# A change to a kernel

A Trainium2 kernel in raw Bass. Each change is traced through the code before it is run; then its result is given, and at the end why.

## The inputs

From the reference program:

~~~python
D_MODEL = 1024
BATCH = 1
SEQ = 512
DEPTH = 1
MLSTM_HEADS = 4
MLSTM_HEAD_DIM = D_MODEL // 8
MLSTM_WIDTH = MLSTM_HEADS * MLSTM_HEAD_DIM
HGRN_HEADS = 4
HGRN_HEAD_DIM = D_MODEL // 8
HGRN_WIDTH = HGRN_HEADS * HGRN_HEAD_DIM
MIX_WIDTH = MLSTM_WIDTH + HGRN_WIDTH
CONV_WIDTH = 4
MLSTM_CHUNK = 64
HGRN_CHUNK = 16
D_FF = ((8 * D_MODEL // 3 + 255) // 256) * 256
FFN_RESIDUAL_WEIGHT = 0.5
EPS = 1e-6
N_MOD = 9
M_NEG = -1e30
PROJ_SPLITS = [MLSTM_WIDTH, MLSTM_WIDTH, MLSTM_WIDTH, MLSTM_WIDTH, 2 * MLSTM_HEADS,
               HGRN_WIDTH, HGRN_WIDTH, HGRN_WIDTH, HGRN_WIDTH]
PROJ_WIDTH = sum(PROJ_SPLITS)
PROJ_IDX = list(np.cumsum(PROJ_SPLITS)[:-1])
DEPTH_2 = 2
GRID_W = 64
N_MIXERS = 2
NA_HEADS = 16
NA_HEAD_DIM = D_MODEL // NA_HEADS
NA_KH = 8
NA_KW = 16
DA_HEADS = 8
DA_HEAD_DIM = D_MODEL // (2 * DA_HEADS)
Q_BLOCK = 128
T5_BUCKETS = 32
T5_MAX_DIST = 128
D_FF_2 = 2816
CONV_WIDTH_2 = 3
PLE_DIM = 256
N_NORMS = 5
N_A_LAYERS = (DEPTH_2 + 1) // 2
def setup_inputs(seed=0):
    out = dict(first_inputs(seed))
    for name, value in second_inputs(seed + 1).items():
        if name != "x":
            out[name + "_2"] = value
    return out
def setup_inputs(seed=0):
    import zlib
    import numpy as np
    out = dict(_drawn_inputs(seed))
    spreads = {}
    factors = {'ffn1_pre_g': 4.535,
     'ffn1_post_g': 5.387,
     'mlstm_conv_b': 37.939,
     'hgrn_norm_g': 13.445,
     'ffn2_pre_g': 4.961,
     'ffn2_post_g': 6.058,
     't5_table_2': 8.0,
     'ffn_conv_b_2': 3.868,
     'mlstm_norm_g': 4.097,
     'da_subln_g_2': 7.377,
     'hgrn_lb_logits': 3.153}
    for name, (base, spread) in spreads.items():
        noise = np.random.default_rng([zlib.crc32(name.encode()), seed]).standard_normal(out[name].shape)
        drawn = base * np.exp(spread * noise) if base else spread * noise
        out[name] = __import__('jax').numpy.asarray(drawn.astype(out[name].dtype))
    for name, factor in factors.items():
        out[name] = (out[name] * factor).astype(out[name].dtype)
    return out
~~~

## The kernel

This version passes the check below. Parts that the changes do not touch are left out, as marked.

~~~python
from contextlib import ExitStack
import numpy as np
import concourse.bass as bass
from concourse import mybir
F32 = mybir.dt.float32
F32R = mybir.dt.float32r
U8 = mybir.dt.uint8
ALU = mybir.AluOpType
ACT = mybir.ActivationFunctionType
P = 128
D = 1024
S = 512
KT = D // P
F = 2816
FT = F // P
UC = 256
UNIT = KT * UC
J = F // UC
TT = S // P
NH = 4
# ... lines 21 to 41 left out
DEFER = (6, 8, 10, 11, 13, 15)
# ... lines 43 to 49 left out
        self.eng, self.sem, self.n = eng, sem, 0
# ... lines 51 to 58 left out
def build(nc, A, out):
    ctx = ExitStack()
    with ctx:
        def sb(name, shape, dt=F32, where=ctx):
            return where.enter_context(nc.sbuf_tensor(name, shape, dt))
        def sem(name):
            return ctx.enter_context(nc.semaphore(name))
# ... lines 66 to 68 left out
        with ExitStack() as c:
            yo_ffn = sb("yo_ffn", [P, KT, S], F32, c)
        with ExitStack() as c:
            ada_y = sb("ada_y", [P, 2, UNIT], F32, c)
        with ExitStack() as c:
            yo_att = sb("yo_att", [P, KT, S], F32, c)
        yh = sb("yh", [P, KT, S], F32R)
        with ExitStack() as c:
            p32 = sb("p32", [P, 2, S], F32, c)
            ph = sb("ph", [P, 2, S], F32R, c)
            pl = sb("pl", [P, 2, S], F32R, c)
        with ExitStack() as c:
            levels = sb("levels", [P, 2, S], F32, c)
            onehot = sb("onehot", [32, BIAS_ROW], F32, c)
            t5rows = sb("t5rows", [8, BIAS_ROW], F32, c)
        yl = sb("yl", [P, KT, S], F32R)
        coef = sb("coef", [P, 6, KT])
        lbc = sb("lbc", [P, 4, NH])
        raw = sb("raw", [P, 2, UNIT])
        wh = sb("wh", [P, 4, KT, P], F32R)
        wl = sb("wl", [P, 4, KT, P], F32R)
# ... lines 90 to 99 left out
        lev = sb("lev", [P, 8, P], U8)
# ... lines 101 to 114 left out
        with ExitStack() as c:
            hidh = sb("hidh", [P, FT, S], F32R, c)
            hidl = sb("hidl", [P, FT, S], F32R, c)
        with ExitStack() as c:
            ada_z = sb("ada_z", [P, 11, UNIT], F32, c)
        with ExitStack() as c:
            mqk = sb("mqk", [P, 2 * NH, S], F32, c)
            mv = sb("mv", [P, TT, S], F32, c)
            mo = sb("mo", [P, NH, S], F32, c)
            hq = sb("hq", [P, NH, S], F32, c)
            hk = sb("hk", [P, NH, S], F32, c)
            hf = sb("hf", [P, NH, S], F32, c)
            hv = sb("hv", [P, TT, S], F32, c)
            hg = sb("hg", [P, NH, S], F32, c)
            att = sb("att", [P, 4, S], F32, c)
# ... lines 130 to 157 left out
        with ExitStack() as c:
            pproj = sb("pproj", [P, KT, S], F32, c)
            gh = sb("gh", [P, KT, S], F32R, c)
            gl = sb("gl", [P, KT, S], F32R, c)
        G = [ctx.enter_context(nc.psum_tensor(f"G{i}", [P, S], F32)) for i in range(4)]
        X = [ctx.enter_context(nc.psum_tensor(f"X{i}", [P, S], F32)) for i in range(4)]
        loaded = [sem("loaded0"), sem("loaded1")]
        hi = sem("hi")
        lo = sem("lo")
        done = sem("done")
        gfree = [sem(f"gfree{i}") for i in range(8)]
# ... lines 169 to 203 left out
        yh_ready = sem("yh_ready")
        y_ready = sem("y_ready")
# ... lines 206 to 228 left out
        nd_mm = sem("nd_mm")
        mt_mm = sem("mt_mm")
# ... lines 231 to 242 left out
        o_ready = sem("o_ready")
# ... lines 244 to 269 left out
        p_in = sem("p_in")
        ph_ready = sem("ph_ready")
# ... lines 272 to 277 stand in the diff
        W = {n: A[n][0] for n in ("ffn1_w_gate", "ffn1_w_up", "ffn1_w_down", "w_in", "w_out", "ffn2_w_gate",
                                  "ffn2_w_up", "ffn2_w_down", "na_w_qkv_2", "na_w_o_2", "da_w_qkv_2", "da_w_o_2")}
        def cols(w, c0, n=UC):
            return w[:, bass.ds(c0, n)].rearrange("(k p) n -> p k n", p=P)
        PS = G + X
        units = []
        UB = {}
        BB = {}
        TB = {}
        BANK = []
        ORD = []
        def phase(name, n_units, tiles, banks=None):
            UB[name], BB[name], TB[name] = len(units), 2 * len(units), len(BANK)
            units.extend([(name, i) for i in range(n_units)])
            for i in range(tiles):
                b = banks[i % len(banks)] if banks else (BANK[-1] + 1) % 4 if BANK else 0
                ORD.append(BANK.count(b))
                BANK.append(b)
        N_FFN_U = 2 * J + 4 * len(CHUNKS)
# ... lines 297 to 310 stand in the diff
        GATE = [lambda c: cols(W["ffn1_w_gate"], c), lambda c: cols(W["ffn2_w_gate"], c),
                lambda c: cols(A["ffn_w_in_2"][0], c), lambda c: cols(A["ffn_w_in_2"][1], c)]
        UP = [lambda c: cols(W["ffn1_w_up"], c), lambda c: cols(W["ffn2_w_up"], c),
              lambda c: cols(A["ffn_w_in_2"][0], c + F), lambda c: cols(A["ffn_w_in_2"][1], c + F)]
        DOWN = [W["ffn1_w_down"], W["ffn2_w_down"], A["ffn_w_out_2"][0], A["ffn_w_out_2"][1]]
        MIX = (("hf", 0), ("hq", 0), ("hi", 0), ("q", 0), ("v", 0), ("k", 0), ("if", 0), ("hf", 1), ("hq", 1),
# ... lines 317 to 320 left out
        QKV = [(kind, g) for g in range(4) for kind in range(3)]
# ... lines 322 to 330 left out
        for z, (kind, x) in enumerate(HEADS):
# ... lines 332 to 347 left out
            return [(BB["mix"] + b, *MIX[b // 2], b % 2, mix_tile(b // 2, b % 2)) for b in ended]
# ... lines 349 to 355 left out
        def unit_dma(n):
            name, i = units[n]
            slot = raw[:, n % 2, :]
            full = slot.rearrange("p (k n) -> p k n", n=UC)
# ... lines 360 to 370 left out
            if name == "mixo":
                return full, cols(W["w_out"], i * UC)
            layer = int(name[-1])
            if name.startswith("qkv"):
# ... lines 375 to 398 stand in the diff
                return ada_y[:, i // 4, :]
# ... lines 400 to 402 left out
        def evicted(eng, g):
            eng.wait_ge(gfree[BANK[g]], ORD[g] + 1)
        def all_evicted(eng, end):
            for b in range(4):
                eng.wait_ge(gfree[b], BANK[:end].count(b))
        def bank_free(eng, g):
            if ORD[g]:
                eng.wait_ge(gfree[BANK[g]], ORD[g])
# ... lines 411 to 433 left out
        def qk_place(x):
            i, r = divmod(x, 6)
            tile, lower = (aq, oh) if r < 2 else (ak, ol)
            n = 2 * i + r % 2
            return tile[:, n, :], qkh[:, 4 * (r // 2) + 2 * (i % 2) + r % 2, :], lower[:, n, :]
        def da_v(x):
# ... lines 440 to 445 stand in the diff
            return R[:, :] if x < 2 * NH else B2[:, 0, 0:S]
        WIN = ((0, 192, 0), (64, 256, 192), (192, 256, 192), (320, 192, 448))
# ... lines 448 to 462 left out
        rows_dram = nc.dram_tensor("t5_rows", (8, BIAS_ROW), F32, kind="Internal").ap()
# ... lines 464 to 469 stand in the diff
            ada = A["ada_w"][0].rearrange("(k p) n -> p k n", p=P)
            def load_ahead(i):
                sp.dma_start(ada_place(i).rearrange("p (k n) -> p k n", n=UC), ada[:, :, i * UC:(i + 1) * UC])\
                    .then_inc(ada_in[i], 16)
            def load(n):
                if n >= 2:
                    sp.wait_ge(lo, 2 * (n - 2) + 2)
                if units[n] == ("mix", GATE_UNIT):
                    full = raw[:, n % 2, :].rearrange("p (k n) -> p k n", n=UC)
# ... lines 479 to 484 stand in the diff
            load(1)
# ... lines 486 to 492 left out
            sp.wait_ge(row_mm, 2)
            load_ahead(10)
            sp.wait_ge(msum_ready, ADA_FIRST)
            load_ahead(12)
# ... lines 497 to 507 stand in the diff
                sp.dma_start(out.rearrange("(k p) t -> p k t", p=P)[:, k, :], h[:, k, :]).then_inc(out_sem, 16)
            sp.wait_ge(out_sem, 16 * KT)
        @block.gpsimd
        def _(pool):
# ... lines 512 to 525 left out
            def na_bands():
                pool.wait_ge(rpb_skew_out, 128)
                pool.wait_ge(done, BB["qkv0"])
                for p in range(8):
                    if p >= 2:
                        pool.wait_ge(nbias_ready, p - 1)
                    for m in range(2):
                        src = bass.AP(skew_dram.tensor, skew_dram.offset + (2 * p + m) * 16 * 8 * 480 + 7 * 32,
                                      [[8 * 480, 16], [480 - 32, 8], [1, UC]])
                        pool.dma_start(nhank[:, p % 2, m, :], src).then_inc(nhank_in[p % 2], 16)
                    if p % 2:
                        na_v(p // 2)
            def da_bands():
                pool.wait_ge(rows_skew_out, 16)
                pool.wait_ge(done, BB["qkv1"])
                for x in range(8):
                    if x >= 2:
                        pool.wait_ge(da_m, 8 * (x - 1))
# ... lines 544 to 549 stand in the diff
            for i in range(16, 36):
                if i > 16:
                    pool.wait_ge(msum_ready, ADA_SEQ.index(i - 1) + 1)
                pool.dma_start(ada_c.rearrange("p (k n) -> p k n", n=UC), ada[:, :, i * UC:(i + 1) * UC])\
# ... lines 554 to 560 left out
            for e, norm in enumerate(NORMS):
                if e == 2:
                    pool.wait_ge(rpb_out, 256)
                    for i in range(8):
                        pool.dma_start(skew_dram[:, i, :], rpb_dram.rearrange("h q r c -> (h q) (r c)"))\
                            .then_inc(rpb_skew_out, 16)
# ... lines 567 to 578 stand in the diff
                    da_bands()
        @block.scalar
        def _(act):
            st = Steps(act, act_sem)
            act.dma_start(vec[:, 0:NVEC], A["vecs"]).then_inc(vec_in, 16)
            act.dma_start(small[:, 0:8], A["small"]).then_inc(vec_in, 16)
            for k in range(KT):
                act.dma_start(h[:, k, :], A["xT"][k * P:(k + 1) * P, :]).then_inc(x_in[k], 16)
            act.dma_start(cst[:, :], A["consts"]).then_inc(consts_in, 16)
            act.wait_ge(vec_in, 32)
            nc.scalar.activation(silc[:, 0:KT], vec[:, VOFF["c"]:VOFF["c"] + KT], ACT.Silu).then_inc(setup_act, 1)
            def setup_loads():
                act.wait_ge(done, BB["ffn0"] + GU)
                act.dma_start(levels[:, :, :], A["levels"].rearrange("p (a s) -> p a s", a=2)).then_inc(setup_in, 16)
                act.dma_start(onehot[:, :], A["onehot"]).then_inc(setup_in, 16)
# ... lines 594 to 600 stand in the diff
                act.wait_ge(setup_pe, 3)
                nc.scalar.activation(lamc[:, 0:2], X[0][:, 0:2], ACT.Exp).then_inc(setup_act, 1)
                for i in range(2):
                    st.step(nc.scalar.activation(t5rows[:, i * S:(i + 1) * S], X[2 + i][0:8, :], ACT.Copy, scale=-1.0))
                st.wait()
                act.dma_start(rows_dram, t5rows[:, :]).then_inc(rows_out, 16)
            def split_hi(hh):
                if hh >= NB:
                    return
                n = hh // 2
# ... lines 611 to 622 stand in the diff
                    act.wait_ge(sq_acc, n - 1)
                nc.scalar.activation(C2[:, n % 2, :], src, ACT.Square, scale=1.0 / 32.0).then_inc(sq_ready, 1)
# ... lines 625 to 632 left out
            def root(e):
# ... lines 634 to 639 left out
                    act.wait_ge(ms_ready, POST[e])
                    of = ms[:, :]
# ... lines 642 to 650 stand in the diff
                        act.wait_ge(y_ready, n - 1)
                    st.do(nc.scalar.activation(B2[:, k % 2, 0:S], A2[:, k % 2, :], ACT.Identity,
                                               scale=scale[:, k:k + 1], bias=bias[:, k:k + 1]))
                    nc.scalar.activation(yh[:, k, :], B2[:, k % 2, 0:S], ACT.Copy).then_inc(yh_ready, 1)
# ... lines 655 to 660 left out
            def out_tile(e, k, b, g, yo):
                act.wait_ge(done, b + 1)
                square(e, k, PS[BANK[g]][:, :])
                nc.scalar.activation(yo[:, k, :], PS[BANK[g]][:, :], ACT.Identity, scale=post_scale(e)[:, k:k + 1])\
                    .then_inc(gfree[BANK[g]], 1)
# ... lines 666 to 672 left out
            def turn(n):
# ... lines 674 to 677 left out
                nc.scalar.activation(x, C2[:, 0, :], ACT.Copy).then_inc(h_turned, 1)
            def ffn(f, e):
                b0, g0, conv, hb = BB[f"ffn{f}"], TB[f"ffn{f}"], f >= 2, FT * f
                for j in range(J):
                    for i in range(2):
                        b, g = b0 + 4 * j + i, g0 + 4 * j + i
                        split_hi(b + 4)
                        act.wait_ge(done, b + 1)
                        if not conv:
# ... lines 687 to 691 left out
                            nc.scalar.activation(to, of, ACT.Silu).then_inc(gfree[BANK[g]], 1)
                    for i in range(2):
# ... lines 694 to 697 left out
                        if conv:
# ... lines 699 to 701 left out
                            bias = vec[:, VOFF["fconv_b"] + FT * (f - 2):VOFF["fconv_b"] + FT * (f - 1)]
# ... lines 703 to 708 stand in the diff
                log_and_exp()
# ... lines 710 to 713 left out
                for s in range(12):
                    for t in range(2):
# ... lines 716 to 726 stand in the diff
                            out_tile(e, 2 * q + t, b, g0 + GU + 2 * q + t, yo_ffn)
                root(e)
                split_hi(b0 + GU + 24 + 3)
            def product(name, e, yo):
                for b in range(8):
# ... lines 732 to 739 stand in the diff
                act.wait_ge(ho_ready, x + 1)
# ... lines 741 to 749 left out
            def head_hi(x, to):
                act.wait_ge(ho2_ready, x + 1)
                nc.scalar.activation(to, A2[:, x % 2, :], ACT.Copy).then_inc(o_hi, 1)
            def mix():
                b0 = BB["mix"]
                def token_rows(dst, half, t, g):
                    to = dst[:, 2 * t:2 * t + 2, half * UC:(half + 1) * UC]
                    nc.scalar.activation(to, PS[BANK[g]][:, :].rearrange("p (a c) -> p a c", a=2), ACT.Copy)\
                        .then_inc(gfree[BANK[g]], 1)
                def log_f(t):
                    act.wait_ge(fg_ready, t + 1)
                    nc.scalar.activation(hf[:, t, :], hf[:, t, :], ACT.Ln).then_inc(ln_ready, 1)
# ... lines 762 to 767 left out
                def block(b, kind, half, t, g):
                    if kind in "qk":
                        act.wait_ge(done, b + 1)
# ... lines 771 to 778 left out
                    act.wait_ge(done, b + 1)
                    if kind in ("v", "hi"):
                        token_rows(mv if kind == "v" else hv, half, t, g)
                        if t:
                            split_hi(b + 3)
# ... lines 784 to 789 stand in the diff
                        if kind == "hg":
                            act.wait_ge(sc_mm, 2 * TT)
                        to = {"hf": hk, "hq": hq}[kind][:, c, :] if kind != "hg" else silu_hg(c)
                        nc.scalar.activation(to, bank[:, :], ACT.Copy).then_inc(gfree[BANK[g]], 1)
# ... lines 794 to 929 left out
            def qk_upper(x):
# ... lines 931 to 933 left out
                tile, upper, _ = qk_place(x)
# ... lines 935 to 986 left out
            def attend_da(e):
# ... lines 988 to 996 left out
                for t in range(34):
# ... lines 998 to 1008 left out
                    if q == 3 and x:
# ... lines 1010 to 1019 stand in the diff
                else:
                    act.wait_ge(ms_ready, POST[e])
                nc.scalar.activation(by_column(B2[:, t % 2, 0:S]), columns_of(h[:, t, :]), ACT.Copy).then_inc(h_back, 1)
            def gate(layer, e):
# ... lines 1024 to 1074 left out
            for layer in range(2):
# ... lines 1076 to 1081 left out
                    y_of_h(e + 2, k, H_BASE[e + 1], yh)
# ... lines 1083 to 1093 stand in the diff
        def _(dve):
            st = Steps(dve, dve_sem)
# ... lines 1096 to 1099 left out
            def setup_one():
                st.do(nc.vector.tensor_tensor(lbc[:, 0, :], lbv[:, 0:4], lbv[:, 4:8], ALU.max))
                st.step(nc.vector.tensor_tensor(lbv[:, 0:4], lbv[:, 0:4], lbc[:, 0, :], ALU.subtract))
                nc.vector.tensor_tensor(lbv[:, 4:8], lbv[:, 4:8], lbc[:, 0, :], ALU.subtract).then_inc(setup_dve, 1)
# ... lines 1104 to 1152 left out
            def split_lo(hh):
                if hh >= NB:
                    return
                dve.wait_ge(hi, hh + 1)
                src, place = half_parts(hh)
                nc.vector.tensor_tensor(place(wl), src, f32(place(wh)), ALU.subtract).then_inc(lo, 1)
# ... lines 1159 to 1185 left out
            def low_of_h(e, k, hi_part, dst):
                dve.wait_ge(yh_ready, KT * PRE[e] + k + 1)
                to, of, upper = dst[:, k, :], h[:, k, :], f32(hi_part[:, k, :])
# ... lines 1189 to 1238 left out
            def post(e, yo, hh=None, behind=None):
                root(e)
                upper, lower = (gh, gl) if e + 1 in (10, 15) else (yh, yl)
                def times_root(k):
                    st.step(nc.vector.tensor_tensor(yo[:, k, :], yo[:, k, :], R[:, :], ALU.mult))
                def add_h(k):
                    st.wait()
                    nc.vector.tensor_tensor(h[:, k, :], h[:, k, :], yo[:, k, :], ALU.add).then_inc(h_ready, 1)
                times_root(0)
                for k in range(KT):
                    add_h(k)
                    if k + 1 < KT:
                        times_root(k + 1)
                    low_of_h(e + 1, k, upper, lower)
                    if k == 0 and hh is not None:
                        split_lo(hh)
                split_lo(behind)
                join_sums(e)
            def ffn(f, e):
                b0, g0, conv, hb = BB[f"ffn{f}"], TB[f"ffn{f}"], f >= 2, FT * f
# ... lines 1259 to 1268 left out
                for j in range(J):
                    for i in range(2):
# ... lines 1271 to 1273 left out
                        if conv:
                            n = FT * (f - 2) + 2 * j + i
                            dve.wait_ge(done, b + 1)
                            nc.vector.tensor_tensor(B2[:, i, step:S + step], PS[BANK[g]][:, :], R[:, :], ALU.mult)\
                                .then_inc(gfree[BANK[g]], 1)
# ... lines 1279 to 1295 left out
                    for i in range(2):
                        b, g = b0 + 4 * j + 2 + i, g0 + 4 * j + 2 + i
                        split_lo(b + 4)
                        dve.wait_ge(done, b + 1)
                        if conv:
                            dve.wait_ge(sg_ready, FT * (f - 2) + 2 * j + i + 1)
                        else:
                            evicted(dve, g0 + 4 * j + i)
                        hid, up = A2[:, i, :], PS[BANK[g]][:, :]
                        if f == 1:
                            hid, up = columns_of(hid), by_column(up)
                        nc.vector.tensor_tensor(hid, hid, up, ALU.mult).then_inc(gfree[BANK[g]], 1)
                        dve.wait_ge(hidh_ready, hb + 2 * j + i + 1)
                        nc.vector.tensor_tensor(hidl[:, 2 * j + i, :], A2[:, i, :], f32(hidh[:, 2 * j + i, :]),
                                                ALU.subtract).then_inc(hid_ready, 1)
                        if f == 0 and j < 10 and (i == 0 or j < 4):
                            weigh(seq)
# ... lines 1313 to 1323 left out
                for s in range(12):
                    for t in range(2):
                        if not (s == 11 and t == 1):
                            split_lo(b0 + GU + 2 * s + t + 4)
                        if f == 0 and s == 6 and t == 1:
# ... lines 1329 to 1338 stand in the diff
                    .then_inc(ho2_ready, 1)
            def head_lo(x, upper, lower):
                dve.wait_ge(o_hi, x + 9)
                nc.vector.tensor_tensor(lower, A2[:, x % 2, :], f32(upper), ALU.subtract).then_inc(o_ready, 1)
# ... lines 1343 to 1346 left out
            def mix():
# ... lines 1348 to 1353 left out
                def conv(b, n, g):
# ... lines 1355 to 1360 left out
                    nc.vector.scalar_tensor_tensor(mqk[:, n, 3:S], bank[:, 0:S - 3], w[:, 0:1], mqk[:, n, 3:S],
                                                   ALU.mult, ALU.add).then_inc(gfree[BANK[g]], 1)
                def block(b, kind, half, t, g):
                    if kind in "qk":
                        conv(b, 2 * half + t + (NH if kind == "k" else 0), g)
                    if kind == "mo":
                        dve.wait_ge(done, b + 1)
# ... lines 1368 to 1388 left out
                def level_sub(x, i):
                    half = 1 << (i - 1)
                    nb = S // (2 * half)
                    src = B2[:, 0 if i <= 7 else 1, 0:S].rearrange("p (b w) -> p b w", w=2 * half)
# ... lines 1393 to 1407 left out
                def level_copy(x, i):
# ... lines 1409 to 1417 left out
                    elif i <= 7:
                        def upper(ap):
# ... lines 1420 to 1440 left out
                def weight_scores(z, x, j):
# ... lines 1442 to 1444 left out
                    if j == 0:
                        dve.wait_ge(nd_mm, z)
                    nc.vector.scalar_tensor_tensor(att[:, j, P * j:S], X[2 + n % 2][:, 0:w], DH ** -0.5,
                                                   C2[:, n % 2, 0:w], ALU.mult, ALU.mult).then_inc(s_ready, 1)
                def finish(z, kind, x, f):
                    o = A2[:, z % 2, :]
                    if kind == "H":
                        if f == 0:
                            level_copy(x, LEVELS)
                        elif f == 1:
# ... lines 1455 to 1460 stand in the diff
                            dve.wait_ge(nd_mm, z + 1)
                            nc.vector.tensor_copy(o, G[2][:, :]).then_inc(ho_ready, 1)
                            dve.wait_ge(em_ready, x + 1)
                            dve.wait_ge(mt_mm, x + 1)
# ... lines 1465 to 1492 left out
                def gate_o(s):
# ... lines 1494 to 1498 left out
                    o, gate = (mo, hf[:, x, :]) if kind == "M" else (hg, silu_hg(x))
# ... lines 1500 to 1712 left out
            def gate(layer, e):
# ... lines 1714 to 1719 stand in the diff
                        dve.wait_ge(h_back, t + 1)
# ... lines 1721 to 1725 left out
                for t in range(KT):
                    g = g0 + t
                    dve.wait_ge(done, b0 + t + 1)
# ... lines 1729 to 1731 left out
                    nc.vector.tensor_tensor(to, of, by, ALU.mult).then_inc(gfree[BANK[g]], 1)
# ... lines 1733 to 1770 left out
            for layer in range(2):
# ... lines 1772 to 1774 left out
                    attend_da(e)
# ... lines 1776 to 1783 stand in the diff
        def _(pe):
# ... lines 1785 to 1824 left out
            def passes(bank, w_h, w_l, xh, xl, first, last, swap=False):
                for i, (w, x) in enumerate(((w_h, xh), (w_l, xh), (w_h, xl))):
                    a, b = (x, w) if swap else (w, x)
                    ins = nc.tensor.matmul(bank, a, b, start=first and i == 0, stop=last and i == 2)
                return ins
            def gemm(b, g, xh, xl, k0=0, kn=KT, k_all=KT, middle=None, at=None):
                s = b % 4
                pe.wait_ge(lo, b + 1)
# ... lines 1833 to 1839 left out
                ins.then_inc(done, 1)
            def opening(b, g, e, count, xh, xl, before=None):
                rounds = KT if count < 4 else KT - 2
                for k in range(rounds):
                    if before is not None:
                        before(k)
                    pe.wait_ge(yh_ready, KT * PRE[e] + k + 1)
                    for i in range(count):
                        if k == 0:
                            pe.wait_ge(lo, b + i + 1)
                            bank_free(pe, g + i)
                        s = (b + i) % 4
                        nc.tensor.matmul(PS[BANK[g + i]][:, :], wh[:, s, k, :], xh[:, k, :], start=k == 0, stop=False)
                        nc.tensor.matmul(PS[BANK[g + i]][:, :], wl[:, s, k, :], xh[:, k, :], start=False, stop=False)
                    pe.wait_ge(y_ready, KT * PRE[e] + k + 1)
                    for i in range(count):
# ... lines 1856 to 1862 stand in the diff
                        s = (b + i) % 4
                        for k in (KT - 2, KT - 1):
                            ins = passes(PS[BANK[g + i]][:, :], wh[:, s, k, :], wl[:, s, k, :], xh[:, k, :],
                                         xl[:, k, :], False, k == KT - 1)
                        ins.then_inc(done, 1)
# ... lines 1868 to 1870 left out
            def token_major_steps(b, g, t, xh, xl):
                n = b // 2
                s = 2 * (n % 2)
                pe.wait_ge(lo, 2 * n + 2)
# ... lines 1875 to 1883 left out
                ins.then_inc(done, 1)
# ... lines 1885 to 1908 left out
                        .then_inc(sq_acc, 1)
# ... lines 1910 to 1915 stand in the diff
                first = 3 if e in DEFER else 4
                opening(b0, g0, e, first, yh, yl, ada_pair if f == 0 else None)
                for x in range(first, GU):
# ... lines 1919 to 1934 left out
            def product(name, e, o_count, xh, xl, first=0):
                pe.wait_ge(o_ready, o_count)
# ... lines 1937 to 1980 left out
                yield from output_steps("mixo", 0, lambda n: o_tile(*O_ORDER[n]), moh, mol,
                                        lambda: pe.wait_ge(s_ready, TT * NH))
            def mix():
                b0, g0 = BB["mix"], TB["mix"]
# ... lines 1985 to 2146 left out
            def na_scores(s):
# ... lines 2148 to 2156 left out
                for i in range(2):
                    qt = 2 * u + i
                    k0, w, _ = WIN[qt]
# ... lines 2160 to 2248 left out
            def attend_da(e):
# ... lines 2250 to 2254 left out
                for t in range(34):
                    x, q = divmod(t, 4)
                    before, behind = da_steps(t)
# ... lines 2258 to 2271 left out
                for _ in side:
# ... lines 2273 to 2295 stand in the diff
                    ada_rows(5 + k // 2)
# ... lines 2297 to 2299 left out
            stat_each(0)
# ... lines 2301 to 2309 stand in the diff
                if layer == 0:
# ... lines 2311 to 2385 left out
~~~

## The check

Each version is built for the chip and then run in the instruction-level simulator with its race detector on. The run must end, and the outputs must be finite and agree with the reference within bounds. A version can fail by a data race, a semaphore race, a deadlock, NaN or inf, wrong values, a read of memory that it has not written, or a refusal by the build. The simulator fills memory that was never written with NaN and refuses most reads of bytes that still belong to an earlier tile.

## Change 1, to the kernel above

~~~diff
--- before.py
+++ after.py
@@ -272,6 +272,12 @@
         pl_ready = sem("pl_ready")
         pg_ready = sem("pg_ready")
         proj_mm = sem("proj_mm")
+        lev_ready = sem("lev_ready")
+        pw_in = sem("pw_in")
+        pw_hi = sem("pw_hi")
+        pw_lo = sem("pw_lo")
+        proj_out = sem("proj_out")
+        pproj_in = sem("pproj_in")
         dve_sem = sem("dve_steps")
         act_sem = sem("act_steps")
         out_sem = sem("out_sem")
@@ -297,14 +303,15 @@
         N_FFN_T = 4 * J + 8
         GU = 4 * J
         phase("ffn0", N_FFN_U, N_FFN_T)
+        phase("proj0", 0, 8, (0, 1, 2, 3))
         phase("mix", 17, 33, (0, 1, 2, 3) + 14 * (0, 1) + (0,))
         phase("mixo", 4, 8, (1, 0, 6, 7, 2, 3, 1, 0))
+        phase("proj1", 0, 8, (2, 3, 1, 0))
         phase("ffn1", N_FFN_U, N_FFN_T)
         for layer in range(2):
             phase(f"qkv{layer}", 12, 24, (0, 1, 2, 3) + 10 * (0, 1))
             phase(f"ao{layer}", 4, 8, (0, 1, 4, 5, 2, 3, 0, 1))
             phase(f"ffn{2 + layer}", N_FFN_U, N_FFN_T)
-            phase(f"proj{layer}", 1, 8, (2, 3))
             phase(f"gate{layer}", 4, 8, (0, 1, 2, 3))
         NU = len(units)
         NB = 2 * NU
@@ -375,24 +382,19 @@
                 return full, cols(W[("na", "da")[layer] + "_w_qkv_2"], QKV[i][0] * D + QKV[i][1] * UC)
             if name.startswith("ao"):
                 return full, cols(W[("na", "da")[layer] + "_w_o_2"], i * UC)
-            if name.startswith("gate"):
-                return full, cols(A["ple_w_gate_2"][layer], i * UC)
-            return slot.rearrange("p (k n) -> p k n", n=D), cols(A["ple_w_proj_2"][layer], 0, D)
+            return full, cols(A["ple_w_gate_2"][layer], i * UC)
         def half_parts(hh):
             n, t = divmod(hh, 2)
             name, i = units[n]
             s = hh % 4
             full = raw[:, n % 2, :].rearrange("p (k n) -> p k n", n=UC)
-            if name.startswith("proj"):
-                return raw[:, n % 2, t * D:(t + 1) * D], lambda w: w[:, s, :, :].rearrange("p k c -> p (k c)")
             if name == "mix" and i == GATE_UNIT and t:
                 return full[:, 0:1, 0:4], lambda w: w[:, s, 0:1, 0:4]
             kn = CHUNKS[(i - 2 * J) % 3][1] if name.startswith("ffn") and i >= 2 * J else KT
             return full[:, 0:kn, t * P:(t + 1) * P], lambda w: w[:, s, 0:kn, :]
         def half_free(hh):
             name, i = units[hh // 2]
-            both = name.startswith("proj") or (name.startswith("qkv") and QKV[i][0] == 2) or \
-                (name == "mix" and MIX[i][0] in ("v", "hi"))
+            both = (name.startswith("qkv") and QKV[i][0] == 2) or (name == "mix" and MIX[i][0] in ("v", "hi"))
             return (hh | 1) + 1 if both else hh + 1
         def ada_place(i):
             if i in (0, 4):
@@ -440,6 +442,13 @@
             return x % 4 * P
         def f32(ap):
             return ap.bitcast(F32)
+        def flat(ap):
+            return ap.rearrange("p a s -> p (a s)")
+        PW = ((flat(mqk[:, 4:8, :]), flat(hidh[:, 0:4, :]), flat(hidl[:, 0:4, :])),
+              (flat(att[:, :, :]), flat(hidl[:, 10:14, :]), flat(hidl[:, 18:22, :])))
+        HALVES = (slice(0, D), slice(D, 2 * D))
+        def pp(layer, t):
+            return (mo, hg)[t // 4][:, t % 4, :] if layer == 0 else (mv, mo)[t // 4][:, t % 4, :]
         def head_bank(x):
             return X[0] if x < 2 * NH else G[3]
         def head_root(x):
@@ -464,6 +473,7 @@
         rows_skew = nc.dram_tensor("t5_skew", (8, P, BIAS_ROW), F32, kind="Internal").ap()
         skew_dram = nc.dram_tensor("rpb_skew", (16 * 16, 8, 15 * 32), F32, kind="Internal").ap()
         rpb_dram = nc.dram_tensor("rpb_rows", (16, 16, 15, 32), F32, kind="Internal").ap()
+        proj_dram = nc.dram_tensor("proj_rows", (2, P, KT, S), F32, kind="Internal").ap()
         block = ctx.enter_context(nc.Block())
         @block.sync
         def _(sp):
@@ -479,6 +489,15 @@
                     sp.dma_start(full[:, :, 32:36], cols(W["w_in"], MIX_COL["if"] + 4, 4)).then_inc(fcols_in, 16)
                 dst, src = unit_dma(n)
                 sp.dma_start(dst, src).then_inc(loaded[n % 2], 16)
+            def load_p(layer):
+                sp.dma_start(p32[:, :, :], A["pT"][layer].rearrange("(k p) t -> p k t", p=P)).then_inc(p_in, 16)
+            def load_pw(layer):
+                sp.dma_start(PW[layer][0].rearrange("p (k n) -> p k n", n=D), cols(A["ple_w_proj_2"][layer], 0, D))\
+                    .then_inc(pw_in, 16)
+            def store_proj(layer):
+                for t in range(KT):
+                    evicted(sp, TB[f"proj{layer}"] + t)
+                    sp.dma_start(proj_dram[layer, :, t, :], pp(layer, t)).then_inc(proj_out, 16)
             for i in (0, 4):
                 load_ahead(i)
             load(0)
@@ -497,11 +516,27 @@
             sp.wait_ge(row_mm, 3)
             load_ahead(14)
             for n in range(4, NU):
+                if n == UB["ffn0"] + 2 * J + 10:
+                    sp.wait_ge(lev_ready, 1)
+                    load_p(0)
+                if n == UB["mixo"]:
+                    sp.wait_ge(pl_ready, 1)
+                    load_p(1)
+                if n == UB["mix"] + 1:
+                    sp.wait_ge(done, BB["ffn0"] + GU + 20)
+                    load_pw(0)
+                if n == UB["ffn1"]:
+                    sp.wait_ge(nd_mm, 8)
+                    load_pw(1)
+                if n == UB["mix"] + 4:
+                    store_proj(0)
+                if n == UB["ffn1"] + 4:
+                    store_proj(1)
                 for layer in range(2):
-                    if n == UB[f"ffn{2 + layer}"] + 2 * J + 4:
-                        sp.wait_ge(done, BB[f"ffn{2 + layer}"] + GU)
-                        sp.dma_start(p32[:, :, :], A["pT"][layer].rearrange("(k p) t -> p k t", p=P))\
-                            .then_inc(p_in, 16)
+                    if n == UB[f"gate{layer}"] + 1:
+                        sp.wait_ge(done, BB[f"ffn{2 + layer}"] + GU + 20)
+                        sp.wait_ge(proj_out, 16 * KT * (layer + 1))
+                        sp.dma_start(pproj[:, :, :], proj_dram[layer]).then_inc(pproj_in, 16)
                 load(n)
             for k in range(KT):
                 sp.wait_ge(h_ready, H_END - KT + k + 1)
@@ -544,6 +579,19 @@
                     src = bass.AP(rows_skew.tensor, rows_skew.offset + x * P * BIAS_ROW + P - 1,
                                   [[BIAS_ROW - 1, P], [1, NAB]])
                     pool.dma_start(dbias[:, x % 2, :], src).then_inc(dbias_in[x % 2], 16)
+            def p_lower(layer):
+                pool.wait_ge(ph_ready, layer + 1)
+                if layer:
+                    pool.wait_ge(proj_mm, KT)
+                nc.gpsimd.tensor_tensor(flat(pl[:, :, :]), flat(p32[:, :, :]), f32(flat(ph[:, :, :])), ALU.subtract)\
+                    .then_inc(pl_ready, 1)
+            def pw_lower(layer):
+                if layer:
+                    pool.wait_ge(mt_mm, NH)
+                src, upper, lower = PW[layer]
+                for i, c in enumerate(HALVES):
+                    pool.wait_ge(pw_hi, 2 * layer + i + 1)
+                    nc.gpsimd.tensor_tensor(lower[:, c], src[:, c], f32(upper[:, c]), ALU.subtract).then_inc(pw_lo, 1)
             ada = A["ada_w"][0].rearrange("(k p) n -> p k n", p=P)
             pool.wait_ge(sq_acc, KT)
             pool.wait_ge(y_ready, KT)
@@ -567,12 +615,16 @@
                     pool.wait_ge(rows_out, 16)
                     pool.dma_start(rows_skew, rows_dram.rearrange("h (a s) -> h a s", a=1)
                                    .broadcast_to([8, P, BIAS_ROW])).then_inc(rows_skew_out, 16)
+                    p_lower(0)
+                    pw_lower(0)
                 if e == 3:
                     for n in range(NH * TT):
                         pool.wait_ge(wexp, n + 1)
                         w = C2[:, n % 2, 0:P]
                         nc.gpsimd.affine_select(out=w, in_=w, compare_op=ALU.is_ge, fill=0.0, base=0,
                                                 pattern=[[1, P]], channel_multiplier=-1).then_inc(wdiag, 1)
+                    p_lower(1)
+                    pw_lower(1)
                 if e == 7:
                     na_bands()
                 if e == 12:
@@ -594,7 +646,8 @@
                 act.dma_start(t5[:, 0:8], A["t5_table_2"]).then_inc(setup_in, 16)
             def setup():
                 act.wait_ge(setup_in, 48)
-                nc.scalar.activation(lev[:, :, :].rearrange("p (a l) s -> p a (l s)", a=2), levels[:, :, :], ACT.Copy)
+                nc.scalar.activation(lev[:, :, :].rearrange("p (a l) s -> p a (l s)", a=2), levels[:, :, :], ACT.Copy)\
+                    .then_inc(lev_ready, 1)
                 act.wait_ge(setup_dve, 1)
                 lbv = vec[:, VOFF["lb"]:VOFF["lb"] + 8]
                 nc.scalar.activation(lbv, lbv, ACT.Exp).then_inc(setup_act, 1)
@@ -611,12 +664,23 @@
                 act.wait_ge(loaded[n % 2], 16 * (n // 2 + 1))
                 if units[n] == ("mix", GATE_UNIT):
                     act.wait_ge(fcols_in, 16)
-                if hh >= 4 and units[hh // 2 - 2][0].startswith("proj"):
-                    act.wait_ge(proj_mm, KT * (int(units[hh // 2 - 2][0][-1]) + 1))
-                elif hh >= 4:
+                if hh >= 4:
                     act.wait_ge(done, half_free(hh - 4))
                 src, place = half_parts(hh)
                 nc.scalar.activation(place(wh), src, ACT.Copy).then_inc(hi, 1)
+            def p_upper(layer):
+                act.wait_ge(p_in, 16 * (layer + 1))
+                if layer:
+                    act.wait_ge(proj_mm, KT)
+                nc.scalar.activation(flat(ph[:, :, :]), flat(p32[:, :, :]), ACT.Copy).then_inc(ph_ready, 1)
+            def pw_upper(layer, i):
+                act.wait_ge(pw_in, 16 * (layer + 1))
+                src, upper, _ = PW[layer]
+                nc.scalar.activation(upper[:, HALVES[i]], src[:, HALVES[i]], ACT.Copy).then_inc(pw_hi, 1)
+            def proj_tile(layer, t):
+                g = TB[f"proj{layer}"] + t
+                act.wait_ge(proj_mm, KT * layer + t + 1)
+                nc.scalar.activation(pp(layer, t), PS[BANK[g]][:, :], ACT.Copy).then_inc(gfree[BANK[g]], 1)
             def square(e, k, src):
                 n = SQ[e] + k
                 if n >= 2:
@@ -642,9 +706,13 @@
                 rsqrt(to, of, lamc[:, 5:6] if e in LATE else lamc[:, 4:5]).then_inc(rstd_ready, 1)
             def pre_bias(e, first=None):
                 if e:
+                    for t in range(2):
+                        proj_tile(e // 2 - 1, t)
                     root(e)
                 scale, bias = pre_scale(e)
                 for k in range(KT) if first is None else first:
+                    if e and 1 <= k < 7:
+                        proj_tile(e // 2 - 1, k + 1)
                     n = KT * PRE[e] + k
                     act.wait_ge(t_ready, KT * (e // 2) + k + 1)
                     if k >= 2:
@@ -703,6 +771,8 @@
                             nc.scalar.activation(A2[:, i, :], C2[:, i, :], ACT.Gelu_apprx_tanh,
                                                  bias=bias[:, 2 * j + i:2 * j + i + 1]).then_inc(sg_ready, 1)
                         evicted(act, g)
+                        if f == 1 and 2 * j + i == 8:
+                            act.wait_ge(proj_out, 2 * 16 * KT)
                         nc.scalar.activation(hidh[:, 2 * j + i, :], A2[:, i, :], ACT.Copy).then_inc(hidh_ready, 1)
                     if f == 1 and 1 <= j < KT + 2:
                         turn(j - 1)
@@ -716,11 +786,14 @@
                         b = b0 + GU + 2 * s + t
                         q, ch = divmod(s, 3)
                         last = s == 11 and t == 1
+                        if f == 0 and s == 10:
+                            if t == 0:
+                                p_upper(0)
+                            else:
+                                pw_upper(0, 0)
+                                pw_upper(0, 1)
                         if not last:
                             split_hi(b + 4)
-                        if conv and s == 6 and t == 0:
-                            act.wait_ge(p_in, 16 * (f - 1))
-                            nc.scalar.activation(ph[:, :, :], p32[:, :, :], ACT.Copy).then_inc(ph_ready, 1)
                         if f == 0 and s == 6 and t == 0:
                             setup()
                         if ch == 2:
@@ -732,8 +805,14 @@
                     if b < 4:
                         split_hi(BB[name] + b + 4)
                     out_tile(e, b, BB[name] + b, TB[name] + b, yo)
+                    if name == "mixo" and b == 3:
+                        p_upper(1)
                     if 4 <= b < 7:
                         split_hi(BB[name] + b + 4)
+                    if name == "mixo" and b in (4, 5):
+                        if b == 4:
+                            act.wait_ge(o_ready, 2 * NH)
+                        pw_upper(1, b - 4)
                 root(e)
                 split_hi(BB[name] + 7 + 4)
             def head_square(x):
@@ -784,6 +863,7 @@
                             split_hi(b + 4)
                         return
                     if kind == "if":
+                        act.wait_ge(proj_out, 16 * KT)
                         nc.scalar.activation(mo[0:4, 0, :], bank[0:4, :], ACT.Copy)
                         nc.scalar.activation(mo[0:4, 1, :], bank[32:36, :], ACT.Copy).then_inc(gfree[BANK[g]], 1)
                     else:
@@ -1010,10 +1090,6 @@
                         head_rsqrt(8 + x - 1)
                 head_norm(15)
                 head_hi(15, oh[:, 7, :])
-            def proj_tile(layer, t):
-                g = TB[f"proj{layer}"] + t
-                act.wait_ge(proj_mm, KT * layer + t + 1)
-                nc.scalar.activation(pproj[:, t, :], PS[BANK[g]][:, :], ACT.Copy).then_inc(gfree[BANK[g]], 1)
             def turn_back(e, t):
                 if t > 1:
                     act.wait_ge(h_ready, H_BASE[e] + t - 1)
@@ -1083,11 +1159,6 @@
                 ffn(2 + layer, e + 3)
                 for k in range(KT):
                     y_of_h(e + 4, k, H_BASE[e + 3], gh)
-                    if k < 4:
-                        proj_tile(layer, 2 * k)
-                        proj_tile(layer, 2 * k + 1)
-                    if k >= KT - 2:
-                        split_hi(BB[f"proj{layer}"] + k - 2)
                 gate(layer, e + 4)
                 e += 5
         @block.vector
@@ -1329,10 +1400,6 @@
                             setup_two()
                         if s % 3 == 2:
                             sum_tile(e + 1, 2 * (s // 3) + t, TB[f"ffn{f}"] + GU + 2 * (s // 3) + t, yo_ffn)
-                        if conv and s == 6 and t == 0:
-                            dve.wait_ge(ph_ready, f - 1)
-                            nc.vector.tensor_tensor(pl[:, :, :], p32[:, :, :], f32(ph[:, :, :]), ALU.subtract)\
-                                .then_inc(pl_ready, 1)
             def head_gain(x, gain, to):
                 dve.wait_ge(hr_ready, x + 1)
                 nc.vector.scalar_tensor_tensor(to, A2[:, x % 2, :], gain, head_root(x), ALU.mult, ALU.mult)\
@@ -1455,6 +1522,8 @@
                             dve.wait_ge(nd_mm, z + 1)
                             nc.vector.tensor_copy(o, G[2][:, :]).then_inc(ho_ready, 1)
                         elif f == 3:
+                            if z == 0:
+                                dve.wait_ge(proj_out, 16 * KT)
                             head_gain(z, vec[:, VOFF["hnorm"] + x:VOFF["hnorm"] + x + 1], hg[:, x, :])
                     else:
                         if f == 0:
@@ -1714,6 +1783,8 @@
                 b0, g0 = BB[f"gate{layer}"], TB[f"gate{layer}"]
                 def add_gate(t):
                     dve.wait_ge(pg_ready, KT * layer + t + 1)
+                    if t == 0:
+                        dve.wait_ge(pproj_in, 16 * (layer + 1))
                     st.do(nc.vector.tensor_tensor(A2[:, t % 2, :], A2[:, t % 2, :], pproj[:, t, :], ALU.mult))
                     old = h[:, t, :]
                     if layer == 0:
@@ -1776,8 +1847,7 @@
                 product(f"ao{layer}", e + 1, yo_att)
                 post(e + 1, yo_att, behind=BB[f"ffn{2 + layer}"] + 3)
                 ffn(2 + layer, e + 2)
-                post(e + 3, yo_ffn, BB[f"proj{layer}"] + 3, BB[f"proj{layer}"] + 4)
-                split_lo(BB[f"proj{layer}"] + 5)
+                post(e + 3, yo_ffn, behind=BB[f"gate{layer}"] + 3)
                 gate(layer, e + 4)
                 e += 5
         @block.tensor
@@ -1856,7 +1926,7 @@
                         ins = nc.tensor.matmul(PS[BANK[g + i]][:, :], wh[:, (b + i) % 4, k, :], xl[:, k, :],
                                                start=False, stop=k == KT - 1)
                         if k == KT - 1:
-                            ins.then_inc(done, 3 if before is not None and e in DEFER and i == 0 else 1)
+                            ins.then_inc(done, 1)
                 if count == 4:
                     pe.wait_ge(y_ready, KT * PRE[e] + KT)
                     for i in range(count):
@@ -1910,6 +1980,17 @@
             def stat_late(e):
                 pe.wait_ge(sq_acc, SQ[e] + KT)
                 nc.tensor.matmul(X[0][:, :], ones[:, :], acc[:, :], start=True, stop=True).then_inc(stat_mm, 1)
+            def proj(layer):
+                g0, (_, upper, lower) = TB[f"proj{layer}"], PW[layer]
+                pe.wait_ge(pl_ready, layer + 1)
+                pe.wait_ge(pw_lo, 2 * (layer + 1))
+                for t in range(KT):
+                    bank_free(pe, g0 + t)
+                    for k in range(2):
+                        c = slice(k * D + t * P, k * D + (t + 1) * P)
+                        ins = passes(PS[BANK[g0 + t]][:, :], upper[:, c], lower[:, c], ph[:, k, :], pl[:, k, :],
+                                     k == 0, k == 1)
+                    ins.then_inc(proj_mm, 1)
             def ffn(f, e):
                 b0, g0 = BB[f"ffn{f}"], TB[f"ffn{f}"]
                 seq = ADA_FIRST
@@ -2273,23 +2354,8 @@
                     pass
             def gate(layer, e):
                 b0, g0 = BB[f"gate{layer}"], TB[f"gate{layer}"]
-                bp, gp = BB[f"proj{layer}"], TB[f"proj{layer}"]
-                s = bp % 4
-                def proj(t):
-                    bank_free(pe, gp + t)
-                    for k in range(2):
-                        ins = passes(PS[BANK[gp + t]][:, :], wh[:, s + k, t, :], wl[:, s + k, t, :], ph[:, k, :],
-                                     pl[:, k, :], k == 0, k == 1)
-                    ins.then_inc(proj_mm, 1)
-                def two_tiles(k):
-                    if k == 0:
-                        pe.wait_ge(lo, bp + 2)
-                        pe.wait_ge(pl_ready, layer + 1)
-                    if k < 4:
-                        proj(2 * k)
-                        proj(2 * k + 1)
-                opening(b0, g0, e, 2, gh, gl, two_tiles)
-                for x in range(2, KT):
+                opening(b0, g0, e, 3, gh, gl)
+                for x in range(3, KT):
                     gemm(b0 + x, g0 + x, gh, gl)
             def ada_pair(k):
                 if k in (1, 2, 4):
@@ -2301,9 +2367,11 @@
             modulate(0)
             modulate(1)
             ffn(0, 0)
+            proj(0)
             pe.wait_ge(consts_in, 16)
             mix()
             product("mixo", 3, 8, moh, mol, 4)
+            proj(1)
             ffn(1, 4)
             e = 6
             for layer in range(2):
~~~

### Trace

1. The diff, in its order.
 - Semaphores `lev_ready`, `pw_in`, `pw_hi`, `pw_lo`, `proj_out`, `pproj_in` are added.
 - Phases `proj0` and `proj1` become zero-unit phases of 8 tiles, before `mix` (banks 0,1,2,3) and before `ffn1` (banks 2,3,1,0). The old one-unit proj phases go.
 - `unit_dma`, `half_parts`, `half_free` lose their proj cases.
 - `PW`, `pp`, `flat`, `HALVES` place weights in `mqk`/`hidh`/`hidl`/`att` and results in `mo`/`hg`/`mv`. `proj_dram` is new.
 - Sync gets `load_p`, `load_pw`, `store_proj` and the `pproj` reload.
 - Pool gets `p_lower`, `pw_lower`.
 - Scalar gets `p_upper`, `pw_upper`, `proj_tile` inside `pre_bias`, and waits on `proj_out`.
 - Vector loses the `pl` subtraction and gets waits on `proj_out` and `pproj_in`.
 - Tensor gets `proj(layer)` after `ffn(0)` and after `mixo`. The triple `done` increment and `two_tiles` go, and `gate` opens with 3.

2. Counts of the opening. The old gate had `opening(..., 2, ..., two_tiles)` with `e in DEFER` and `i == 0`, adding 3 to `done` to cover the proj unit's two halves. With no proj unit, two halves leave the numbering, and each of the gate's 8 tiles gives 1. `opening` with 3 followed by `range(3, KT)` gives 3 + 5 = 8. `post(e + 3, ..., behind=BB[gate]+3)` splits the fourth half. The numbering closes.

3. Weight space. `mqk[:, 4:8, :]` is 4*512 = 2048 elements, and `cols(proj, 0, D)` is 2*1024 = 2048. In `proj`, `c = k*D + t*P` ends at 1024 + 896 + 128 = 2048. The F32R slices and the bitcasts agree in shape. Pool touches only SBUF, as the Trainium skill requires of GpSimd.

4. Addresses of `p32`, `ph`, `pl`. They are allocated in an ExitStack after `yh` and released. `levels`, `onehot`, `t5rows` then take the same start and are released, and `yl = sb("yl", [P, KT, S], F32R)` takes it again. Each row k of `yl` is 2048 bytes, so `p32` (4096 bytes) is `yl[:, 0:2]`, `ph` is `yl[:, 2:4]`, `pl` is `yl[:, 4:6]`. Before the change, these buffers were filled only after `done >= BB[ffn2+layer] + GU`, when the gate and up products had read `yl`. The gate that followed used `gh`, `gl`.

5. `load_p(0)`, at n = UB["ffn0"] + 32. `lev_ready` is raised after the copy out of `levels`. `levels` itself was loaded behind `done >= BB["ffn0"] + GU`, so `yl` is free then. `ph(0)` lies on `onehot`: `setup` waited `setup_pe >= 3` before reading the banks computed with it. `pl(0)` lies on `t5rows`: Pool waits `rows_out >= 16` first. These close.

6. Question: is `yl` free of mix's input when `load_p(1)` writes `p32`? The code is `if n == UB["mixo"]: sp.wait_ge(pl_ready, 1); load_p(1)`. `pl_ready >= 1` is reached before mix starts, since PE's `proj(0)` needs it, so it orders nothing here. The remaining order comes from the preceding `load(n)` with n = mix+16: `sp.wait_ge(lo, 2 * (n - 2) + 2)`, that is, both halves of unit mix+14 split. Splitting those needs `done` from `half_free(hh - 4)`, that is, the tiles of unit mix+12. Nothing makes Sync wait for the tiles of units mix+13 to mix+16.

7. Those tiles are projections of the normalised input by `w_in` (17 mix units, 33 tiles). `passes` multiplies each with `xh` and `xl` over k = 0..7, so they read rows 0 and 1 of the lower part. The call lines inside `mix` are left out. `pre_bias` writes the upper part to `yh`, and `post` selects `gh, gl` only for e + 1 in (10, 15), so the partner is `yl`. Units mix+15 and mix+16 need `lo` values beyond the one Sync waited for, so their reads can come after the DMA has written raw input over `yl[:, 0:2]`. No semaphore joins the two. The suspicion stands.

8. Question: can mix's own `yl` overwrite `ph` and `pl` while `proj(0)` reads them? Scalar in `pre_bias(2)` evicts tiles 0 and 1, then tile k+1 before round k. At k = 2 it has waited `proj_mm >= 4` and raises `yh_ready`. Vector may then form `yl[:, 2, :]`, which is `ph[:, 0, :]`. PE tiles 4 to 7 still read `ph[:, 0, :]`. At k = 4 only `proj_mm >= 6` is known and `yl[:, 4, :]` is `pl[:, 0, :]`, which tiles 6 and 7 read. At k = 6 all eight are known, too late for rows 2 to 5. Vector's modulated write is in left-out, unchanged lines, which cannot name the timing of the newly placed `proj`. The same shape recurs at `pre_bias(4)` with `proj(1)`. This is a second unordered pair.

9. Question: does `proj(0)` deadlock on banks? Tiles 4 and 5 need tiles 0 and 1 evicted, which occurs before `root(2)`. Tiles 6 and 7 need evictions after `root(2)`. Whether PE's statistic for e = 2 precedes `proj(0)` is in left-out lines; `join_sums` and `ms` suggest it is ready earlier. No cycle is shown.

10. The rest. `store_proj(0)` sits behind `evicted`, and the writers of `mo` and `hg` wait `proj_out >= 128`. The write of `hidh` row 8 or 10 in ffn1: `hidl` rows 10 to 13 hold weights read by `proj(1)`, which PE runs before ffn1's products. The `pproj` reload waits `proj_out` 128 or 256, the full count of all stores, as the Trainium skill asks of DMA completion. `add_gate` waits `pproj_in`.

11. Weighing. Steps 6 and 8 both give accesses to the same SBUF bytes with no ordering. Step 8 comes earlier in the run and step 6 is the plainer one. Either would be reported by the race detector before outputs are compared. The bank question of step 9 has no printed cycle. The forecast is a data race on the bytes shared by `yl` and `p32`/`ph`/`pl`.

Verdict before the run: it fails with a data race (chance of passing: 9 in 100).

### Result

The version failed with a data race.

~~~text
RaceCondition: Single-core race (core 0)
WRITE(yl) without proper synchronization with prior op READ(ph) which is PE instruction #1741, but this WRITE is only synchronized with PE instructions through #1721.
Prior Instruction I-11167 :  PE Matmult out=[dt.float32@G3_set:[[512, 128], [1, 512]]] in=[dt.float32r@ph_set:[[1024, 128], [1, 512]], dt.float32r@hidl_set+896:[[11264, 128], [1, 128]]] start_tensor_calc=False stop_tensor_calc=False tile_size=(128, 128) tile_position=(0, 0) 
Current Instruction I-5325 : DVE TensorTensor wait:S[yh_ready]>=11 out=[dt.float32r@yl_set+1024:[[4096, 128], [1, 512]]] in=[dt.float32@tmpB_set:[[1056, 128], [1, 512]], dt.float32@yh_set+1024:[[4096, 128], [1, 512]]] op=AluOpType.subtract  update:S[y_ready]++1
~~~

## Trying a fix

Step 8: the `yl_set+1024` write with `yh_ready` at 11 is e = 2, k = 2; #1741 is tile 7 reading `ph`. #1721 fits tile 3's last matmul. Scalar must await all eight before that round. Step 6's `load_p(1)` slip is mended too.

~~~diff
--- before.py
+++ after.py
@@ -520,6 +520,7 @@
                     sp.wait_ge(lev_ready, 1)
                     load_p(0)
-                if n == UB["mixo"]:
+                if n == UB["mixo"] + 2:
                     sp.wait_ge(pl_ready, 1)
+                    sp.wait_ge(done, BB["mixo"])
                     load_p(1)
                 if n == UB["mix"] + 1:
@@ -714,4 +715,6 @@
                     if e and 1 <= k < 7:
                         proj_tile(e // 2 - 1, k + 1)
+                    if e and k == 2:
+                        act.wait_ge(proj_mm, KT * (e // 2))
                     n = KT * PRE[e] + k
                     act.wait_ge(t_ready, KT * (e // 2) + k + 1)
~~~

At k = 2 `proj_tile` has evicted tiles 0 to 3, so tensor tiles 4 to 7 can finish and the wait closes no cycle. `load_p(1)` now follows every mix tile; it delays only mixo unit 2 onward, whose split already needs `done` above `BB["mixo"]`. Main risks: the place of the norm statistic for e = 4, likely before `proj(1)`, and a later race among the reused rows of `hidl` and `att`. Chance of passing: 62 in 100.

The patched version passed the check.

The pass confirms that waiting for all eight tiles at k = 2 orders the writer behind every `ph` and `pl` reader and closes no bank cycle; `e // 2` covers `proj(1)` too. It cures the fault. Rounds 2 to 5 of `pre_bias` no longer overlap tiles 4 to 7. The `load_p(1)` hunk rests on step 6, whose reader lines are left out; no run tested it alone. The patched version was not run on a chip.

## Why change 1 failed

The deciding rule, from code and message: a writer must be ordered behind every earlier reader of the aliased bytes, and a `proj_mm` of 4 covers tiles 0 to 3 only. Before the change, `gate` read `ph` and `pl` while its input was in `gh` and `gl`.

A chip is exposed too: the Trainium skill's architecture page calls unsynchronised access by parallel engines a real hazard. Corruption would depend on timing; not run.

The trace in hindsight. The forecast was right. Step 8 decided it. It relied on left-out Vector lines, and the message settles that doubt.

Step 10 says "hidh row 8 or 10" and gives the weights in `hidl` rows 10 to 13 as the reason. The guard is `2 * j + i == 8`: Scalar waits before it writes row 8, so rows 8 and later are covered. What it protects is the stored results: `mqk` takes the first eight rows of the reused region, so `mv` and `mo`, where `pp(1, t)` puts the tiles, share bytes with `hidh` rows 8 to 15.

Step 6's second race, `load_p(1)` over `yl[:, 0:2]`, was never reported by a run. Step 7 leaves its reader lines unprinted, so it is likely. The patched version moves the load to `UB["mixo"] + 2`, behind `done` >= `BB["mixo"]`. Step 8's recurrence with `proj(1)` is closed by the same new line, which waits for 16 at e = 4. Step 9 left a bank cycle open on left-out lines; the patched version keeps that order and completes.

To carry over. When a change moves a use of aliased SBUF buffers to a new time, list who else owns each row then, and compare the semaphore value each new writer holds with the last tile that reads that row, not the first.
